# A change to a kernel

A Trainium2 kernel in Tile for eight cores. Each change is traced through the code before it is run; then its result is given, and at the end why.

## The reference

~~~python
import math
import jax, jax.numpy as jnp
from jax import lax
import numpy as np
D_MODEL = 1024
BATCH = 1
SEQ = 1024
DEPTH = 2
N_MIXERS = 2
EXPAND = 2
D_INNER = EXPAND * D_MODEL
CONF_KERNEL = 31
HEADDIM = 64
SSD_HEADS = D_INNER // HEADDIM
SSD_GROUPS = 4
D_STATE = 128
SSD_CONV = 5
CHUNK = 128
SSD_CONV_DIM = D_INNER + 2 * SSD_GROUPS * D_STATE
SSD_IN = D_INNER + SSD_CONV_DIM + 2 * SSD_HEADS
N_CONF_LAYERS = (DEPTH + 1) // 2
N_SSD_LAYERS = DEPTH // 2
EPS = 1e-5
kernel_name = "bidir_conformer_ssd_hybrid"
def rmsnorm(x, w):
    xf = x.astype(jnp.float32)
    y = xf * lax.rsqrt(jnp.mean(xf * xf, axis=-1, keepdims=True) + EPS)
    return (y * w.astype(jnp.float32)).astype(x.dtype)
def layernorm(x, w, b):
    xf = x.astype(jnp.float32)
    mu = jnp.mean(xf, axis=-1, keepdims=True)
    xc = xf - mu
    var = jnp.mean(xc * xc, axis=-1, keepdims=True)
    y = xc * lax.rsqrt(var + EPS)
    return (y * w.astype(jnp.float32) + b.astype(jnp.float32)).astype(x.dtype)
def dwconv_centred(x, w, b):
    width, ch = w.shape
    pad = (width - 1) // 2
    y = lax.conv_general_dilated(
        x, w[:, None, :].astype(x.dtype), window_strides=(1,), padding=[(pad, pad)],
        dimension_numbers=("NWC", "WIO", "NWC"), feature_group_count=ch)
    return y + b.astype(x.dtype)
def conformer_mixer(h, w_in, dw_w, dw_b, ln_w, ln_b, w_out):
    proj = h @ w_in
    v, g, z = jnp.split(proj, 3, axis=-1)
    u = v * jax.nn.sigmoid(g)
    u = dwconv_centred(u, dw_w, dw_b)
    u = layernorm(u, ln_w, ln_b)
    u = jax.nn.silu(u) * jax.nn.silu(z)
    return u @ w_out
def ssd_chunked(x, dt, A, B, C):
    in_dtype = x.dtype
    f32 = jnp.float32
    x, dt, A, B, C = (t.astype(f32) for t in (x, dt, A, B, C))
    b, s, H, P = x.shape
    G, N = B.shape[2], B.shape[3]
    hpg = H // G
    nc = s // CHUNK
    xdt = (x * dt[..., None]).reshape(b, nc, CHUNK, G, hpg, P)
    a = (dt * A).reshape(b, nc, CHUNK, G, hpg)
    a = jnp.transpose(a, (0, 3, 4, 1, 2))
    Bc = B.reshape(b, nc, CHUNK, G, N)
    Cc = C.reshape(b, nc, CHUNK, G, N)
    acs = jnp.cumsum(a, axis=-1)
    diff = acs[..., :, None] - acs[..., None, :]
    mask = jnp.tril(jnp.ones((CHUNK, CHUNK), dtype=bool))
    Lmat = jnp.where(mask, jnp.exp(jnp.where(mask, diff, 0.0)), 0.0)
    CB = jnp.einsum("bclgn,bcsgn->bgcls", Cc, Bc)
    M = CB[:, :, None] * Lmat
    y_diag = jnp.einsum("bghcls,bcsghp->bclghp", M, xdt)
    decay_states = jnp.exp(acs[..., -1:] - acs)
    states = jnp.einsum("bclgn,bghcl,bclghp->bcghpn", Bc, decay_states, xdt)
    chunk_decay = jnp.exp(acs[..., -1])
    def step(hstate, inp):
        dec, st = inp
        return hstate * dec[..., None, None] + st, hstate
    h0 = jnp.zeros((b, G, hpg, P, N), f32)
    _, state_in = lax.scan(step, h0, (jnp.moveaxis(chunk_decay, 3, 0), jnp.moveaxis(states, 1, 0)))
    state_in = jnp.moveaxis(state_in, 0, 1)
    y_off = jnp.einsum("bclgn,bcghpn,bghcl->bclghp", Cc, state_in, jnp.exp(acs))
    y = (y_diag + y_off).reshape(b, s, H, P)
    return y.astype(in_dtype)
def ssd_mixer(h, w_in, conv_w, conv_b, dt_bias, A_log, D_skip, norm_w, w_out):
    b, s, _ = h.shape
    proj = h @ w_in
    z = proj[..., :D_INNER]
    xBC = proj[..., D_INNER:D_INNER + SSD_CONV_DIM]
    dt_raw = proj[..., D_INNER + SSD_CONV_DIM:]
    xBC = jax.nn.silu(dwconv_centred(xBC, conv_w, conv_b))
    xs = xBC[..., :D_INNER].reshape(b, s, SSD_HEADS, HEADDIM)
    Bm = xBC[..., D_INNER:D_INNER + SSD_GROUPS * D_STATE].reshape(b, s, SSD_GROUPS, D_STATE)
    Cm = xBC[..., D_INNER + SSD_GROUPS * D_STATE:].reshape(b, s, SSD_GROUPS, D_STATE)
    dt = jax.nn.softplus(dt_raw.reshape(b, s, 2, SSD_HEADS).astype(jnp.float32)
                         + dt_bias.astype(jnp.float32))
    A = -jnp.exp(A_log.astype(jnp.float32))
    y_fwd = ssd_chunked(xs, dt[:, :, 0], A[0], Bm, Cm)
    flip = lambda t: jnp.flip(t, axis=1)
    y_bwd = flip(ssd_chunked(flip(xs), flip(dt[:, :, 1]), A[1], flip(Bm), flip(Cm)))
    y = y_fwd + y_bwd + xs * D_skip[:, None].astype(xs.dtype)
    y = y.reshape(b, s, D_INNER)
    y = rmsnorm(y * jax.nn.silu(z), norm_w)
    return y @ w_out
def setup_float32(seed: int = 0) -> dict:
    key = jax.random.key(0)
    ks = jax.random.split(key, 20)
    f32 = jnp.float32
    NC, NS = N_CONF_LAYERS, N_SSD_LAYERS
    x = jax.random.normal(ks[0], (BATCH, SEQ, D_MODEL), f32)
    norm_w = 1.0 + 0.02 * jax.random.normal(ks[1], (DEPTH, D_MODEL), f32)
    final_norm_w = 1.0 + 0.02 * jax.random.normal(ks[2], (D_MODEL,), f32)
    cm_w_in = jax.random.normal(ks[3], (NC, D_MODEL, 3 * D_INNER), f32) * D_MODEL ** -0.5
    cm_dw_w = jax.random.normal(ks[4], (NC, CONF_KERNEL, D_INNER), f32) * CONF_KERNEL ** -0.5
    cm_dw_b = 0.02 * jax.random.normal(ks[5], (NC, D_INNER), f32)
    cm_ln_w = 1.0 + 0.02 * jax.random.normal(ks[6], (NC, D_INNER), f32)
    cm_ln_b = 0.02 * jax.random.normal(ks[7], (NC, D_INNER), f32)
    cm_w_out = jax.random.normal(ks[8], (NC, D_INNER, D_MODEL), f32) * D_INNER ** -0.5
    ssd_w_in = jax.random.normal(ks[9], (NS, D_MODEL, SSD_IN), f32) * D_MODEL ** -0.5
    ssd_conv_w = jax.random.normal(ks[10], (NS, SSD_CONV, SSD_CONV_DIM), f32) * SSD_CONV ** -0.5
    ssd_conv_b = 0.02 * jax.random.normal(ks[11], (NS, SSD_CONV_DIM), f32)
    u = jax.random.uniform(ks[12], (NS, 2, SSD_HEADS), f32)
    dt0 = jnp.exp(u * (math.log(0.1) - math.log(0.001)) + math.log(0.001))
    ssd_dt_bias = dt0 + jnp.log(-jnp.expm1(-dt0))
    ssd_A_log = jnp.log(jax.random.uniform(ks[13], (NS, 2, SSD_HEADS), f32, 1.0, 16.0))
    ssd_D = 1.0 + 0.1 * jax.random.normal(ks[14], (NS, SSD_HEADS), f32)
    ssd_norm_w = 1.0 + 0.02 * jax.random.normal(ks[15], (NS, D_INNER), f32)
    ssd_w_out = jax.random.normal(ks[16], (NS, D_INNER, D_MODEL), f32) * D_INNER ** -0.5
    return {"x": x, "norm_w": norm_w, "final_norm_w": final_norm_w,
            "cm_w_in": cm_w_in, "cm_dw_w": cm_dw_w, "cm_dw_b": cm_dw_b,
            "cm_ln_w": cm_ln_w, "cm_ln_b": cm_ln_b, "cm_w_out": cm_w_out,
            "ssd_w_in": ssd_w_in, "ssd_conv_w": ssd_conv_w, "ssd_conv_b": ssd_conv_b,
            "ssd_dt_bias": ssd_dt_bias, "ssd_A_log": ssd_A_log, "ssd_D": ssd_D,
            "ssd_norm_w": ssd_norm_w, "ssd_w_out": ssd_w_out}
def reference_float32(x, norm_w, final_norm_w, cm_w_in, cm_dw_w, cm_dw_b, cm_ln_w, cm_ln_b, cm_w_out,
              ssd_w_in, ssd_conv_w, ssd_conv_b, ssd_dt_bias, ssd_A_log, ssd_D, ssd_norm_w, ssd_w_out):
    h = x
    for i in range(DEPTH):
        hn = rmsnorm(h, norm_w[i])
        j = i // N_MIXERS
        if i % N_MIXERS == 0:
            out = conformer_mixer(hn, cm_w_in[j], cm_dw_w[j], cm_dw_b[j], cm_ln_w[j], cm_ln_b[j], cm_w_out[j])
        else:
            out = ssd_mixer(hn, ssd_w_in[j], ssd_conv_w[j], ssd_conv_b[j], ssd_dt_bias[j], ssd_A_log[j],
                            ssd_D[j], ssd_norm_w[j], ssd_w_out[j])
        h = h + out
    return rmsnorm(h, final_norm_w)
_drawn_inputs = setup_float32
def setup_float32(seed=0):
    import zlib
    import numpy as np
    out = dict(_drawn_inputs(seed))
    spreads = {}
    factors = {'final_norm_w': 2.783,
     'cm_dw_b': 3.303,
     'cm_ln_w': 5.369,
     'cm_ln_b': 6.457,
     'ssd_conv_b': 2.683,
     'ssd_norm_w': 3.952}
    for name, (base, spread) in spreads.items():
        noise = np.random.default_rng([zlib.crc32(name.encode()), seed]).standard_normal(out[name].shape)
        drawn = base * np.exp(spread * noise) if base else spread * noise
        out[name] = __import__('jax').numpy.asarray(drawn.astype(out[name].dtype))
    for name, factor in factors.items():
        out[name] = (out[name] * factor).astype(out[name].dtype)
    return out
def setup_inputs():
    return {k: jnp.asarray(v).astype(jnp.bfloat16) for k, v in setup_float32(0).items()}
def reference(**inputs):
    out = reference_float32(**{k: v.astype(jnp.float32) for k, v in inputs.items()})
    return jax.tree.map(lambda v: v.astype(jnp.bfloat16), out)
~~~

## The kernel

This version passes the check below. Parts that the changes do not touch are left out, as marked.

~~~python
from contextlib import ExitStack
import concourse.bass as bass
from concourse import mybir
from concourse.replica_groups import PhysicalAddress, get_dma_mask_from_physical, logical_to_physical_core_id
BF = mybir.dt.bfloat16
F32 = mybir.dt.float32
ACT = mybir.ActivationFunctionType
ALU = mybir.AluOpType
ENG = mybir.EngineType
G = [list(range(8))]
EPS = 1e-5
def input_shard_spec():
    return {}
def kernel(tc, ins, outs):
    nc = tc.nc
    x = ins["x"][0]
    out = outs[0][0]
    sdma = nc.sync.dma_start
    gdma = nc.gpsimd.dma_start
    with (
        tc.sbuf_pool(name="const", bufs=1) as cp,
        tc.sbuf_pool(name="big", bufs=1) as bp,
        tc.sbuf_pool(name="work", bufs=2) as wp,
        tc.psum_pool(name="psum", bufs=1) as pp,
        tc.tile_pool(name="dram", bufs=1, space=bass.MemoryType.DRAM) as dp,
        ExitStack() as order,
    ):
        def k4(name, shape):
            return bp.tile(shape, BF, name=name, tag="k4", bufs=7)
        def k2(name, shape):
            return bp.tile(shape, BF, name=name, tag="k2", bufs=10)
        def k8(name, shape):
            return bp.tile(shape, BF, name=name, tag="k8", bufs=4)
        def ps_mm(name="mm"):
            return pp.tile([128, 512], F32, name=name, tag="mm", bufs=4)
        def ps_acc(name="acc"):
            return pp.tile([128, 512], F32, name=name, tag="acc", bufs=2)
        def ps_tp(name="tp"):
            return pp.tile([128, 1024], BF, name=name, tag="tp", bufs=2)
        man = {ENG.SP, ENG.PE, ENG.Activation, ENG.Pool}
        order.enter_context(tc.manual_schedule(engines=man | {ENG.DVE}))
# ... lines 42 to 54 left out
        dww = cp.tile([32, 256], BF, name="dww")
        nc.vector.memset(dww[:], 0.0)
        sdma(out=dww[0:31, :], in_=ins["cm_dw_w"][0][:, bass.ds(pid * 256, 256)])
        vec = cp.tile([38, 128], BF, name="vec")
# ... lines 59 to 69 left out
        rowb = cp.tile([128, 5, 4], BF, name="rowb")
# ... lines 71 to 73 left out
        warm = cp.tile([128, 512], BF, name="warm")
        nc.vector.memset(warm[:], 0.5)
        def keep_warm(n):
            ps = pp.tile([128, 512], F32, name="wps", tag="tp", bufs=2)
            for _ in range(n):
                nc.tensor.matmul(ps[:], lhsT=warm[:, 0:128], rhs=warm[:], start=True, stop=True)
        keep_warm(15)
        onesf = cp.tile([128, 128], F32, name="onesf")
        nc.gpsimd.memset(onesf[:], 1.0)
        identf = cp.tile([128, 128], F32, name="identf")
        nc.gpsimd.affine_select(out=identf[:], in_=onesf[:], compare_op=ALU.is_equal, fill=0.0, base=0,
                                pattern=[[-1, 128]], channel_multiplier=1)
        ident = cp.tile([128, 128], BF, name="ident")
        nc.vector.tensor_copy(out=ident[:], in_=identf[:])
        mhalf = cp.tile([128, 8], F32, name="mhalf")
        nc.gpsimd.memset(mhalf[:], -0.5)
        vecn = cp.tile([16, 128], BF, name="vecn")
        gdma(out=vecn[:], in_=ins["norm_w"].rearrange("l (k p) -> (l k) p", p=128))
        onemean = cp.tile([128, 1], BF, name="onemean")
        nc.vector.memset(onemean[:], 1.0 / 2048)
        onesb = cp.tile([128, 128], BF, name="onesb")
        nc.vector.memset(onesb[:], 1.0)
        hid = cp.tile([128, 32], BF, name="hid")
# ... lines 97 to 100 left out
        ss = cp.tile([128, 8], F32, name="ss")
        rs = cp.tile([128, 8], F32, name="rs")
        dgx = k2("dgx", [128, 8, 128])
        hnT = [k8(f"hnT{h}", [128, 8, 512]) for h in range(2)]
        def sq_x(i):
            nc.scalar.activation(out=junk[:], in_=xt[i][:, 0, :], func=ACT.Square, accum_out=ss[:, 2 * i:2 * i + 1])
            nc.vector.scalar_tensor_tensor(out=h1[:], in0=xt[i][:, 1, :], scalar=1.0, in1=xt[i][:, 1, :], op0=ALU.mult, op1=ALU.mult,
                                           accum_out=ss[:, 2 * i + 1:2 * i + 2])
        def fin_x(i):
            sl = slice(2 * i, 2 * i + 2)
            nc.vector.tensor_scalar(out=rs[:, sl], in0=ss[:, sl], scalar1=1.0 / 1024, scalar2=EPS, op0=ALU.mult, op1=ALU.add)
            nc.gpsimd.tensor_tensor(out=rs[:, sl], in0=rs[:, sl], in1=mhalf[:, 0:2], op=ALU.pow)
        def dg_x(i):
            for t in (2 * i, 2 * i + 1):
                nc.vector.tensor_scalar(out=dgx[:, t, :], in0=ident[:], scalar1=rs[:, t:t + 1], scalar2=None, op0=ALU.mult)
        junk = wp.tile([128, 1024], BF, name="junk", tag="junk", bufs=1)
        h1 = bp.tile([128, 1024], F32, name="h1")
        def xpose(half):
            for k in range(8):
                ps = ps_mm("tx")
                for t in range(4):
                    i = 4 * half + t
                    nc.tensor.matmul(ps[:, t * 128:(t + 1) * 128], lhsT=xt[i // 2][:, i % 2, k * 128:(k + 1) * 128],
                                     rhs=dgx[:, i, :], start=True, stop=True)
                if k % 2 == 0:
                    nc.vector.tensor_scalar(out=hnT[half][:, k, :], in0=ps[:], scalar1=vn[:, k:k + 1], scalar2=None, op0=ALU.mult)
                else:
                    nc.scalar.activation(out=hnT[half][:, k, :], in_=ps[:], func=ACT.Copy, scale=vn[:, k:k + 1])
        def proj(w, cb, half):
            ps = ps_mm()
            for k in range(8):
                nc.tensor.matmul(ps[:], lhsT=w[:, k, cb * 128:(cb + 1) * 128], rhs=hnT[half][:, k, :], start=(k == 0), stop=(k == 7))
            return ps
# ... lines 134 to 139 left out
        def glu(cb, half, between=None):
            pv = proj(wv[0], cb, half)
            if between:
                between()
            pg = proj(wv[1], cb, half)
            th = wp.tile([128, 512], BF, name="th", tag="th")
            nc.scalar.activation(out=th[:], in_=pg[:], func=ACT.Tanh, scale=0.5)
            nc.vector.scalar_tensor_tensor(out=upad[cb][:, 15 + half * 512:15 + half * 512 + 512], in0=th[:], scalar=1.0,
                                           in1=pv[:], op0=ALU.add, op1=ALU.mult)
# ... lines 149 to 156 left out
        vn = cp.tile([128, 16], F32, name="vn")
# ... lines 158 to 165 left out
        trile = cp.tile([128, 128], F32, name="trile")
        nc.gpsimd.affine_select(out=trile[:], in_=onesf[:], compare_op=ALU.is_ge, fill=0.0, base=0,
                                pattern=[[1, 128]], channel_multiplier=-1)
        trige = cp.tile([128, 128], F32, name="trige")
        nc.gpsimd.affine_select(out=trige[:], in_=onesf[:], compare_op=ALU.is_ge, fill=0.0, base=0,
                                pattern=[[-1, 128]], channel_multiplier=1)
        NEG = -1.0e30
        negm = cp.tile([128, 2, 128], BF, name="negm")
# ... lines 174 to 177 left out
        cst = cp.tile([16, 512], BF, name="cst")
        fzd = dp.tile([2, 33280], BF, name="fzd")
        gxd = dp.tile([8, 16, 128], BF, name="gxd")
        tsel = cp.tile([16, 2, 4], F32, name="tsel")
# ... lines 182 to 186 left out
        zt = wp.tile([128, 520], BF, name="zt", tag="E", bufs=4)
# ... lines 188 to 191 left out
        vc = cp.tile([128, 38], F32, name="vc")
# ... lines 193 to 197 left out
        dwT = cp.tile([128, 2, 32], BF, name="dwT")
        nc.vector.tensor_copy(out=dwT[:], in_=dps[:, 0:64].rearrange("p (a b) -> p a b", a=2))
        dwst = cp.tile([128, 2, 4, 8], BF, name="dwst")
# ... lines 201 to 204 left out
        wd = bp.tile([128, 2, 32, 32], BF, name="wd", tag="k5", bufs=1)
# ... lines 206 to 210 left out
        wo1 = bp.tile([128, 16, 1024], BF, name="wo1", tag="k32", bufs=1)
        wo1src = ins["cm_w_out"][0].rearrange("(k p) n -> p k n", p=128)
        usts = []
        def shift(cb):
            ust = k8(f"ust{cb}", [128, 4, 1032])
            ud = dp.tile([128, 1056], BF, name=f"ud{cb}")
            sdma(out=ud[:], in_=upad[cb][:])
            for q in range(4):
                sdma(out=ust[32 * q:32 * q + 32, :, :], in_=ud[:, 8 * q:8 * q + 1032].rearrange("(g c) t -> c g t", c=32))
            usts.append(ust)
        glu(0, 1)
        xown = bp.tile([128, 1024], BF, name="xown")
# ... lines 223 to 227 left out
        wbc = bp.tile([128, 8, 128], BF, name="wbc")
        sdma(out=wbc[:], in_=win2[:, :, bass.ds(grp * 128 + odd * 512 + 4096, 128)])
        wx = bp.tile([128, 8, 256], BF, name="wx")
# ... lines 231 to 235 left out
        wzd = bp.tile([128, 8, 264], BF, name="wzd")
# ... lines 237 to 242 left out
        order.enter_context(tc.manual_schedule(engines=man))
# ... lines 244 to 250 left out
        def zproj(cb, half):
            pz = proj(wv[2], cb, half)
            nc.scalar.activation(out=zs[cb][:, half * 4:half * 4 + 4, :], in_=pz[:].rearrange("p (s t) -> p s t", s=4), func=ACT.Silu)
        def conv31(cb):
            for half in range(2):
                ps = ps_acc("cv")
                for i in range(8):
                    for cg in range(4):
                        nc.tensor.matmul(ps[32 * cg:32 * cg + 32, :], lhsT=wd[:, cb, cg * 8 + i, :],
                                         rhs=usts[cb][:, cg, half * 512 + i:half * 512 + i + 512],
                                         start=(i == 0), stop=(i == 7), tile_position=(0, 32 * cg))
                nc.scalar.activation(out=us[cb][:, half * 4:half * 4 + 4, :], in_=ps[:].rearrange("p (s t) -> p s t", s=4),
                                     func=ACT.Identity, bias=vc[:, 18 + cb:19 + cb])
# ... lines 264 to 275 left out
        wo2 = bp.tile([128, 16, 1024], BF, name="wo2")
# ... lines 277 to 280 left out
        fnw = bp.tile([128, 1024], BF, name="fnw")
# ... lines 282 to 293 left out
        lst = cp.tile([128, 4], F32, name="lst")
# ... lines 295 to 299 left out
        dgl = cp.tile([128, 128], BF, name="dgl")
        nc.vector.tensor_scalar(out=dgl[:], in0=ident[:], scalar1=lst[:, 3:4], scalar2=None, op0=ALU.mult)
        mrc = cp.tile([128, 128], BF, name="mrc")
# ... lines 303 to 307 left out
        rstd = cp.tile([128, 128], BF, name="rstd")
# ... lines 309 to 311 left out
        mrow = cp.tile([128, 128], BF, name="mrow")
        nc.scalar.activation(out=mrow[:], in_=mrp[:, 0:128], func=ACT.Copy)
        gT = k4("gT", [128, 2, 8, 128])
        po = [ps_acc(f"po{n}") for n in range(2)]
        def ln_mm(cb, q):
            sl = slice(4 * q, 4 * q + 4)
            yt = wp.tile([128, 4, 128], BF, name="yt", tag="yt")
            nc.vector.tensor_tensor(out=yt[:], in0=ur[cb][:, sl, :], in1=rstd[:].unsqueeze(1).broadcast_to([128, 4, 128]), op=ALU.mult)
            ps = ps_mm("ln")
            for j in range(4):
                s = 2 * (4 * q + j) + cb
                reg = ps[:, j * 128:(j + 1) * 128]
                nc.tensor.matmul(reg, lhsT=dgw[:, s, :], rhs=yt[:, j, :], start=True, stop=False)
                nc.tensor.matmul(reg, lhsT=lnr[:, s * 128:(s + 1) * 128], rhs=mrow[:], start=False, stop=True)
            sg = wp.tile([128, 4, 128], BF, name="sg", tag="sg")
            nc.scalar.activation(out=sg[:], in_=ps[:].rearrange("p (a b) -> p a b", a=4), func=ACT.Silu)
            nc.vector.tensor_tensor(out=gT[:, cb, sl, :], in0=sg[:], in1=zr[cb][:, sl, :], op=ALU.mult)
        for cb in range(2):
            for q in range(2):
                ln_mm(cb, q)
        def wo_mm(n, i):
            cb, r = i // 8, i % 8
            nc.tensor.matmul(po[n][:], lhsT=gT[:, cb, r, :], rhs=wo1[:, 2 * r + cb, n * 512:(n + 1) * 512], start=(i == 0), stop=(i == 15))
        h1b = k2("h1b", [128, 1024])
        hs = [k2(f"hs{n}", [128, 4, 128]) for n in range(2)]
        sq = cp.tile([128, 2], F32, name="sq")
        def h1_out(n):
            ns = slice(n * 512, (n + 1) * 512)
            nc.vector.tensor_tensor(out=h1b[:, ns], in0=po[n][:], in1=xown[:, ns], op=ALU.add)
            nc.vector.tensor_tensor(out=h1[:, ns], in0=po[n][:], in1=xown[:, ns], op=ALU.add)
            nc.scalar.activation(out=junk[:, 0:512], in_=h1[:, ns], func=ACT.Square, accum_out=sq[:, n:n + 1])
        def h1_t(n):
            tp = ps_tp("tph")
            for k in range(4):
                nc.tensor.transpose(tp[:, k * 128:(k + 1) * 128], h1b[:, (4 * n + k) * 128:(4 * n + k + 1) * 128], ident[:])
            nc.vector.tensor_tensor(out=hs[n][:], in0=tp[:, 0:512].rearrange("p (k t) -> p k t", k=4),
                                    in1=vn[:, 8 + 4 * n:12 + 4 * n].unsqueeze(2).broadcast_to([128, 4, 128]), op=ALU.mult)
        for i in range(16):
            wo_mm(0, i)
        h1_out(0)
        for i in range(5):
            wo_mm(1, i)
        h1_t(0)
        for i in range(5, 16):
            wo_mm(1, i)
        h1_out(1)
        h1_t(1)
        rsm = cp.tile([128, 1], F32, name="rsm")
        nc.vector.tensor_tensor(out=rsm[:], in0=sq[:, 0:1], in1=sq[:, 1:2], op=ALU.add)
        nc.vector.tensor_scalar(out=rsm[:], in0=rsm[:], scalar1=1.0 / 1024, scalar2=EPS, op0=ALU.mult, op1=ALU.add)
        hr = [k8(f"hr{n}", [128, 8, 4, 128]) for n in range(2)]
        rsall = cp.tile([128, 8, 1], F32, name="rsall")
        rs1 = cp.tile([128, 1], F32, name="rs1")
        with tc.collective(replica_groups=G, shared_outs=[hr[0][:], hr[1][:], rsall[:]], sems=3) as cc:
            n0 = cc.remote_dma_broadcast_einops(hr[0][:], hs[0][:], remote_sem=cc.sems[0], repeat="R p k t -> S p R k t")
            n1 = cc.remote_dma_broadcast_einops(hr[1][:], hs[1][:], remote_sem=cc.sems[1], repeat="R p k t -> S p R k t")
            nc.gpsimd.tensor_tensor(out=rs1[:], in0=rsm[:], in1=mhalf[:, 0:1], op=ALU.pow)
            n2 = cc.remote_dma_broadcast_einops(rsall[:], rs1[:], remote_sem=cc.sems[2], repeat="R p f -> S p R f")
            cc.wait_inc(cc.sems[0], n0, acquire=[hr[0][:]])
            cc.wait_inc(cc.sems[1], n1, acquire=[hr[1][:]])
            cc.wait_inc(cc.sems[2], n2, acquire=[rsall[:]])
        rowf = cp.tile([128, 20], F32, name="rowf")
        nc.vector.tensor_copy(out=rowf[:], in_=rowb[:].rearrange("p a b -> p (a b)"))
        dg = bp.tile([128, 3, 5, 128], BF, name="dg", tag="k5", bufs=1)
# ... lines 376 to 379 left out
        DI = bp.tile([128, 4, 128], BF, name="DI")
# ... lines 381 to 389 left out
        nc.vector.memset(rawb[:, 1026:1028], 0.0)
        jb = [(half, ps_acc("pb")) for half in range(2)]
        def pj(job, n):
            half, ps = job
            for k in range(4):
                nc.tensor.matmul(ps[:], lhsT=wbc[:, 4 * n + k, :], rhs=hr[n][:, half * 4:half * 4 + 4, k, :],
                                 start=(n == 0 and k == 0), stop=(n == 1 and k == 3))
        dtr = cp.tile([128, 2, 8, 4], F32, name="dtr")
        def zmm(c, ps, n):
            for k in range(4):
                nc.tensor.matmul(ps[:, 0:264], lhsT=hr[n][:, c, k, :], rhs=wzd[:, 4 * n + k, :],
                                 start=(n == 0 and k == 0), stop=(n == 1 and k == 3))
        def zout(c, ps):
            nc.vector.scalar_tensor_tensor(out=dtr[:, :, c, :], in0=ps[:, 256:264].rearrange("p (d j) -> p d j", d=2),
                                           scalar=rsall[:, c, :], in1=rowf[:, 0:8].rearrange("p (d j) -> p d j", d=2), op0=ALU.mult, op1=ALU.add)
            nc.scalar.activation(out=zg[:, c, :], in_=ps[:, 0:256], func=ACT.Silu, scale=rsall[:, c, :])
        FX = [k8(f"FX{d}", [128, 8, 512]) for d in range(2)]
        GX = k4("GX", [128, 16, 128])
        for d in range(2):
            nc.gpsimd.memset(FX[d][:], 0.0)
        nc.gpsimd.memset(GX[:], 0.0)
        nc.gpsimd.memset(GX[0:16], 1.0)
# ... lines 412 to 419 left out
        def rsrow(half):
            pr = pp.tile([128, 512], F32, name="pr", tag="tp", bufs=2)
            for t in range(4):
                dr = wp.tile([128, 128], BF, name="dr", tag="dr", bufs=4)
                nc.vector.tensor_scalar(out=dr[:], in0=ident[:], scalar1=rsall[:, 4 * half + t, :], scalar2=None, op0=ALU.mult)
                nc.tensor.matmul(pr[:, t * 128:(t + 1) * 128], lhsT=onesb[:], rhs=dr[:], start=True, stop=True)
            nc.scalar.activation(out=rsb[:, half * 512:(half + 1) * 512], in_=pr[:], func=ACT.Copy)
        for c in range(4):
            zmm(c, pz[c], 1)
# ... lines 429 to 437 left out
        tmp = cp.tile([128, 64], F32, name="tmp")
        dtv = cp.tile([128, 64], F32, name="dtv")
        lndt = cp.tile([128, 64], F32, name="lndt")
        av = cp.tile([128, 64], F32, name="av")
        arow = cp.tile([128, 8], F32, name="arow")
        dum = cp.tile([128, 1], F32, name="dum")
        def v4(t):
            return t[:].rearrange("p (d c j) -> p d c j", d=2, c=8)
        nc.vector.scalar_tensor_tensor(out=tmp[:], in0=dt2, scalar=-1.0, in1=dt2, op0=ALU.mult, op1=ALU.min)
        nc.scalar.activation(out=arow[:], in_=rowf[:, 8:16], func=ACT.Exp)
        nc.scalar.activation(out=tmp[:], in_=tmp[:], func=ACT.Exp)
        nc.scalar.activation(out=tmp[:], in_=tmp[:], func=ACT.Ln, bias=1.0)
        nc.vector.scalar_tensor_tensor(out=dtv[:], in0=dt2, scalar=0.0, in1=tmp[:], op0=ALU.max, op1=ALU.add)
        nc.vector.tensor_scalar(out=arow[:], in0=arow[:], scalar1=-1.0, scalar2=None, op0=ALU.mult)
        for d in range(2):
            nc.vector.tensor_tensor(out=v4(av)[:, d], in0=v4(dtv)[:, d], in1=arow[:, 4 * d:4 * d + 4].unsqueeze(1).broadcast_to([128, 8, 4]), op=ALU.mult)
        nc.vector.tensor_scalar(out=tmp[:], in0=dtv[:], scalar1=1e-30, scalar2=None, op0=ALU.max)
        nc.scalar.activation(out=lndt[:], in_=tmp[:], func=ACT.Ln)
        for job in jb:
            pj(job, 1)
        for half, ps in jb:
            nc.vector.tensor_tensor(out=rawb[:, 2 + half * 512:514 + half * 512], in0=ps[:], in1=rsb[:, half * 512:(half + 1) * 512], op=ALU.mult)
        def xproj(b, half):
            ps = ps_mm("px")
            for k in range(8):
                nc.tensor.matmul(ps[:], lhsT=wx[:, k, b * 128:(b + 1) * 128], rhs=hr[k // 4][:, half * 4:half * 4 + 4, k % 4, :],
                                 start=(k == 0), stop=(k == 7))
            nc.vector.tensor_tensor(out=rawx[:, b, 2 + half * 512:514 + half * 512], in0=ps[:], in1=rsb[:, half * 512:(half + 1) * 512], op=ALU.mult)
        pf = ps_mm("pf")
        for d in range(2):
            nc.tensor.matmul(pf[:, 32 * d:32 * d + 32], lhsT=(trile if d == 0 else trige)[:], rhs=av[:, 32 * d:32 * d + 32], start=True, stop=True)
        pt = ps_mm("pt")
        nc.tensor.matmul(pt[:, 0:64], lhsT=onesf[:], rhs=av[:], start=True, stop=True)
        Fc = cp.tile([128, 64], F32, name="Fc")
        nc.vector.tensor_copy(out=Fc[:], in_=pf[:, 0:64])
        Gc = cp.tile([128, 64], F32, name="Gc")
        nc.vector.tensor_tensor(out=Gc[:], in0=lndt[:], in1=Fc[:], op=ALU.subtract)
        fhl = cp.tile([128, 2, 128], BF, name="fhl")
        for i, src in enumerate((Fc, Gc)):
            nc.vector.tensor_copy(out=fhl[:, i, 0:64], in_=src[:])
            nc.vector.tensor_tensor(out=fhl[:, i, 64:128], in0=src[:], in1=fhl[:, i, 0:64], op=ALU.subtract)
        wst = cp.tile([128, 64], F32, name="wst")
        nc.vector.tensor_tensor(out=wst[:], in0=pt[:, 0:64], in1=Gc[:], op=ALU.add)
        nc.scalar.activation(out=wst[:], in_=wst[:], func=ACT.Exp)
        dec = cp.tile([128, 64], F32, name="dec")
        nc.scalar.activation(out=dec[:], in_=pt[:, 0:64], func=ACT.Exp)
        expF = cp.tile([128, 64], F32, name="expF")
        nc.scalar.activation(out=expF[:], in_=Fc[:], func=ACT.Exp)
        xproj(0, 0)
        bown = k2("bown", [128, 1024])
        for half in range(2):
            ps = ps_acc("cv5")
            for t in range(5):
                nc.tensor.matmul(ps[:], lhsT=dg[:, 2, t, :], rhs=rawb[:, half * 512 + t:half * 512 + t + 512], start=(t == 0), stop=(t == 4))
            nc.scalar.activation(out=bown[:, half * 512:(half + 1) * 512], in_=ps[:], func=ACT.Silu, bias=vc[:, 20:21])
        late = bp.tile([128, 16, 1024], BF, name="late", tag="k32", bufs=1)
        bcT = k4("bcT", [128, 2, 1024])
        Hin = late[:, 8:12, :].rearrange("p a (b d e) -> p (a b) d e", b=2, d=2)
        Mall = late[:, 12:16, :].rearrange("p a (b t) -> p (a b) t", b=2)
        for d in range(2):
            nc.gpsimd.memset(Hin[:, 0 if d == 0 else 7, d, :], 0.0)
        with tc.collective(replica_groups=G, shared_outs=[bcT[:]], sems=1, alternate_barrier_sems=True) as cc:
            for arm in tc.SwitchCoreId([ENG.Pool], n=128):
                for to in (arm.logical ^ 1, int(arm.logical)):
                    phys = logical_to_physical_core_id(to, arm.node_id_4)
# ... lines 503 to 506 left out
        xch = k4("xch", [128, 2, 1024])
        def convx(b, half):
            ps = ps_acc("cv5x")
            for t in range(5):
                nc.tensor.matmul(ps[:], lhsT=dg[:, b, t, :], rhs=rawx[:, b, half * 512 + t:half * 512 + t + 512], start=(t == 0), stop=(t == 4))
            nc.scalar.activation(out=xch[:, b, half * 512:(half + 1) * 512], in_=ps[:], func=ACT.Silu, bias=vc[:, 36 + b:37 + b])
        ptr = ps_tp("ptr")
        for i in range(2):
            nc.tensor.transpose(ptr[:, i * 128:(i + 1) * 128], fhl[:, i, :], ident[:])
        FG = cp.tile([128, 2, 128], BF, name="FG")
# ... lines 517 to 521 left out
        for d in range(2):
            for q in range(2):
                sdma(out=FX[d][4 * q:4 * q + 4], in_=fzd[q, 0:32768].rearrange("(h c n) -> h c n", h=4, n=512)[:, 8 * d:8 * d + 8, :])
            if d == 0:
                sdma(out=GX[8:16, :, :], in_=gxd[:])
        xproj(0, 1)
        xproj(1, 0)
        xproj(1, 1)
        xtm = k4("xtm", [128, 8, 256])
        btm = k2("btm", [128, 8, 128])
        cbs = k2("cbs", [128, 8, 128])
        xw = [k4(f"xw{d}", [128, 8, 4, 64]) for d in range(2)]
        def expo(c):
            Ed = []
            for d in range(2):
                pD = ps_mm("pD")
                nc.tensor.matmul(pD[:], lhsT=ident[:], rhs=negm[:, d, :].unsqueeze(1).broadcast_to([128, 4, 128]), start=True, stop=False)
                nc.tensor.matmul(pD[:], lhsT=GX[:, 8 * d + c, :], rhs=FX[d][:, c, :], start=False, stop=True)
                E = wp.tile([128, 512], BF, name="E", tag="E", bufs=4)
                nc.scalar.activation(out=E[:], in_=pD[:], func=ACT.Exp)
                Ed.append(E)
            nc.vector.tensor_tensor(out=Mall[:, c], in0=Ed[0][:], in1=Ed[1][:], op=ALU.add)
        def cbmm(half):
            pcb = pp.tile([128, 512], F32, name="pcb", tag="tp", bufs=2)
            for i in range(4):
                cs = slice((4 * half + i) * 128, (4 * half + i + 1) * 128)
                nc.tensor.matmul(pcb[:, i * 128:(i + 1) * 128], lhsT=bcT[:, 0, cs], rhs=bcT[:, 1, cs], start=True, stop=True)
            nc.scalar.activation(out=cbs[:, 4 * half:4 * half + 4, :], in_=pcb[:].rearrange("p (a t) -> p a t", a=4), func=ACT.Copy)
        def mmul(c):
            M = Mall[:, c].rearrange("p (h t) -> p h t", h=4)
            nc.vector.tensor_tensor(out=M, in0=M, in1=cbs[:, c, :].unsqueeze(1).broadcast_to([128, 4, 128]), op=ALU.mult)
        def xtr(half):
            tpx = ps_tp("tpx")
            for i in range(4):
                c = 4 * half + i
                for b in range(2):
                    o = i * 256 + b * 128
                    nc.tensor.transpose(tpx[:, o:o + 128], xch[:, b, c * 128:(c + 1) * 128], ident[:])
            nc.vector.tensor_copy(out=xtm[:, 4 * half:4 * half + 4, :], in_=tpx[:].rearrange("p (c f) -> p c f", c=4))
        def xw_fwd(lo, hi):
            nc.vector.tensor_tensor(out=xw[0][:, lo:hi].rearrange("p c h e -> p (c h) e"), in0=xtm[:, lo:hi, :].rearrange("p c (h e) -> p (c h) e", h=4),
                                    in1=wst[:, 4 * lo:4 * hi].unsqueeze(2).broadcast_to([128, 4 * (hi - lo), 64]), op=ALU.mult)
        def xw_bwd(c):
            o = 32 + 4 * c
            nc.gpsimd.tensor_tensor(out=xw[1][:, c], in0=xtm[:, c, :].rearrange("p (h e) -> p h e", h=4),
                                    in1=wst[:, o:o + 4].unsqueeze(2).broadcast_to([128, 4, 64]), op=ALU.mult)
        sbw = [bp.tile([128, 256], BF, name=f"sbw{i}", tag="sbw", bufs=3) for i in range(7)]
        def state(step):
            ps = ps_acc("sS")
            for d in range(2):
                c = step if d == 0 else 7 - step
                nc.tensor.matmul(ps[:, d * 256:(d + 1) * 256], lhsT=btm[:, c, :], rhs=xw[d][:, c].rearrange("p h e -> p (h e)"), start=True, stop=True)
            for d, eng in ((0, nc.vector), (1, nc.gpsimd)):
                c = step if d == 0 else 7 - step
                cn = c + 1 if d == 0 else c - 1
                o = 32 * d + 4 * c
                src = ps[:, d * 256:(d + 1) * 256]
                if step == 0:
                    nc.scalar.activation(out=Hin[:, cn, d, :], in_=src, func=ACT.Copy)
                    continue
                if d == 1:
                    nc.scalar.activation(out=sbw[step][:], in_=src, func=ACT.Copy)
                    src = sbw[step][:]
                dh = wp.tile([128, 256], BF, name=f"dh{d}", tag=f"dh{d}", bufs=1)
                eng.tensor_tensor(out=dh[:].rearrange("p (h e) -> p h e", h=4), in0=Hin[:, c, d, :].rearrange("p (h e) -> p h e", h=4),
                                  in1=dec[:, o:o + 4].unsqueeze(2).broadcast_to([128, 4, 64]), op=ALU.mult)
                eng.tensor_tensor(out=Hin[:, cn, d, :], in0=dh[:], in1=src, op=ALU.add)
        ysd = k4("ysd", [128, 8, 2, 128])
        ysum = cp.tile([128, 8], F32, name="ysum")
        def outp(c):
            cs = slice(c * 128, (c + 1) * 128)
            M = Mall[:, c].rearrange("p (h t) -> p h t", h=4)
            pyo = ps_mm("pyo")
            nc.tensor.matmul(pyo[:], lhsT=bcT[:, 1, cs], rhs=Hin[:, c].rearrange("p d e -> p (d e)"), start=True, stop=True)
            pyd = ps_acc("pyd")
            for h in range(4):
                hs_ = slice(h * 64, (h + 1) * 64)
                nc.tensor.matmul(pyd[:, hs_], lhsT=DI[:, h, :], rhs=xtm[:, c, hs_], start=True, stop=False)
                nc.tensor.matmul(pyd[:, hs_], lhsT=M[:, h, :], rhs=xtm[:, c, hs_], start=False, stop=True)
            yo = wp.tile([128, 2, 4, 64], F32, name="yo", tag="yo")
            nc.vector.tensor_tensor(out=yo[:], in0=pyo[:].rearrange("p (d h e) -> p d h e", d=2, h=4),
                                    in1=v4(expF)[:, :, c, :].unsqueeze(3).broadcast_to([128, 2, 4, 64]), op=ALU.mult)
            y2 = wp.tile([128, 256], F32, name="y2", tag="y2")
            nc.gpsimd.tensor_tensor(out=y2[:], in0=yo[:, 0].rearrange("p h e -> p (h e)"), in1=yo[:, 1].rearrange("p h e -> p (h e)"), op=ALU.add)
            y3 = wp.tile([128, 256], BF, name="y3", tag="y3")
            nc.vector.tensor_tensor(out=y3[:], in0=y2[:], in1=pyd[:, 0:256], op=ALU.add)
            yg = wp.tile([128, 256], BF, name="yg", tag="yg", bufs=4)
            nc.vector.tensor_tensor(out=yg[:], in0=y3[:], in1=zg[:, c, :], op=ALU.mult)
            return yg
        def ytr(c, yg):
            jk = wp.tile([128, 256], BF, name="jk", tag="jk", bufs=1)
            nc.scalar.activation(out=jk[:], in_=yg[:], func=ACT.Square, accum_out=ysum[:, c:c + 1])
            pyt = ps_tp("pyt")
            for b in range(2):
                nc.tensor.transpose(pyt[:, b * 128:(b + 1) * 128], yg[:, b * 128:(b + 1) * 128], ident[:])
            for b in range(2):
                nc.scalar.activation(out=ysd[:, c, b, :], in_=pyt[:, b * 128:(b + 1) * 128], func=ACT.Copy, scale=snw[:, b:b + 1])
        pend = []
        def out_step(c):
            pend.append((c, outp(c)))
        def fin_step(c):
            assert pend[0][0] == c
            ytr(*pend.pop(0))
        convx(0, 0)
        convx(1, 0)
        convx(0, 1)
        xtr(0)
        convx(1, 1)
        nc.scalar.activation(out=dum[:], in_=onesf[:, 0:1], func=ACT.Exp)
        xw_fwd(0, 4)
        tpb = ps_tp("tpb")
        for c in range(8):
            nc.tensor.transpose(tpb[:, c * 128:(c + 1) * 128], bcT[:, 0, c * 128:(c + 1) * 128], ident[:])
        nc.vector.tensor_copy(out=btm[:], in_=tpb[:].rearrange("p (c t) -> p c t", c=8))
        expo(3)
        xtr(1)
        for c in (7, 6):
            xw_bwd(c)
        xw_fwd(4, 7)
        cbmm(0)
        expo(4)
        ops = {"S": state, "E": expo, "M": mmul, "O": out_step, "F": fin_step, "W": xw_bwd, "C": cbmm}
        for op in "S0 W5 M3 S1 W4 C1 E2 S2 W3 M4 E5 S3 W2 M2 O3 S4 W1 E1 M5 O4 S5 E6 M1 F3 O2 S6 F4 M6 O5 E0 F2 M0 O1 E7 F5 M7 O6 F1 O0 F6 O7 F0 F7".split():
            ops[op[0]](int(op[1]))
        yr = k4("yr", [128, 8, 2, 128])
        ysr = cp.tile([128, 8], F32, name="ysr")
        with tc.collective(replica_groups=G, shared_outs=[yr[:], ysr[:]], sems=2) as cc:
            n0 = cc.remote_dma_broadcast_einops(yr[:], ysd[:], remote_sem=cc.sems[0], rearrange="R p S c t -> S p R c t")
            n1 = cc.remote_dma_broadcast_einops(ysr[:].unsqueeze(2), ysum[:].unsqueeze(2), remote_sem=cc.sems[1], rearrange="R p S t -> S p R t")
            cc.wait_inc(cc.sems[0], n0, acquire=[yr[:]])
            cc.wait_inc(cc.sems[1], n1, acquire=[ysr[:]])
        yrf = yr[:].rearrange("p r c t -> p (r c) t")
        po = [ps_acc(f"pq{n}") for n in range(2)]
        for n in range(2):
            for s in range(16):
                nc.tensor.matmul(po[n][:], lhsT=yrf[:, s, :], rhs=wo2[:, s, n * 512:(n + 1) * 512], start=(s == 0), stop=(s == 15))
        t2 = cp.tile([128, 4], F32, name="t2")
        nc.vector.reduce_sum(out=t2[:, 0:1], in_=ysr[:], axis=mybir.AxisListType.X)
        nc.vector.tensor_scalar(out=t2[:, 0:1], in0=t2[:, 0:1], scalar1=1.0 / 2048, scalar2=EPS, op0=ALU.mult, op1=ALU.add)
        nc.gpsimd.tensor_tensor(out=t2[:, 1:2], in0=t2[:, 0:1], in1=mhalf[:, 0:1], op=ALU.pow)
        sq3 = cp.tile([128, 2], F32, name="sq3")
        hw = bp.tile([128, 512], F32, name="hw", tag="k2", bufs=10)
        ob = k2("ob", [128, 1024])
        for n in range(2):
            ns = slice(n * 512, (n + 1) * 512)
            nc.vector.scalar_tensor_tensor(out=h1[:, ns], in0=po[n][:], scalar=t2[:, 1:2], in1=h1[:, ns], op0=ALU.mult, op1=ALU.add)
            nc.scalar.activation(out=junk[:, 0:512], in_=h1[:, ns], func=ACT.Square, accum_out=sq3[:, n:n + 1])
            if n == 0:
                nc.gpsimd.tensor_tensor(out=hw[:], in0=h1[:, ns], in1=fnw[:, ns], op=ALU.mult)
        nc.vector.tensor_tensor(out=t2[:, 2:3], in0=sq3[:, 0:1], in1=sq3[:, 1:2], op=ALU.add)
        nc.vector.tensor_scalar(out=t2[:, 2:3], in0=t2[:, 2:3], scalar1=1.0 / 1024, scalar2=EPS, op0=ALU.mult, op1=ALU.add)
        nc.gpsimd.tensor_tensor(out=t2[:, 3:4], in0=t2[:, 2:3], in1=mhalf[:, 0:1], op=ALU.pow)
        nc.vector.scalar_tensor_tensor(out=ob[:, 512:1024], in0=h1[:, 512:1024], scalar=t2[:, 3:4], in1=fnw[:, 512:1024], op0=ALU.mult, op1=ALU.mult)
        nc.scalar.activation(out=ob[:, 0:512], in_=hw[:], func=ACT.Copy, scale=t2[:, 3:4])
        oa = late[:, 8:11, :]
        oc = [late[:, 11 + 2 * n:13 + 2 * n, :].rearrange("p a (b f) -> p (a b) f", b=2) for n in range(2)]
        sdma(out=out[0:128, :], in_=ob[:])
        with tc.collective(replica_groups=G, shared_outs=[oa, oc[0], oc[1]], sems=3) as cc:
            for step in range(3):
                for arm in tc.SwitchCoreId([ENG.Pool], n=128):
                    me = arm.logical % 8
                    peers = [logical_to_physical_core_id(arm.logical - me + r, arm.node_id_4) for r in range(8)]
                    masks = [get_dma_mask_from_physical(p, peers[0]) for p in peers]
                    to = PhysicalAddress.from_phys(peers[0], node_id=arm.node_id_4)
                    dest = dict(remote_sem=cc.sems[step], pid=to.pnc, routing_id=to.rid, dma_engine_mask=masks[me])
                    mine = range(1, 4) if step == 0 else range(4, 8)
                    if me == 0:
                        if step == 0:
                            cc.wait_entry_barrier(synchronizes=[oa])
                        cc.wait_inc(cc.sems[step], sum(masks[r].bit_count() for r in mine), acquire=[oa if step == 0 else oc[step - 1]])
                    elif me in mine:
                        if step == 0:
                            cc.remote_dma(oa[:, me - 1, :], ob[:], **dest)
                        else:
                            cc.remote_dma(oc[step - 1][:, me - 4, :], ob[:, (step - 1) * 512:step * 512], **dest)
                    elif step == 0:
                        cc.wait_entry_barrier(synchronizes=[oa])
                if step == 0:
                    sdma(out=out[128:512, :].rearrange("(r p) f -> p r f", p=128), in_=oa)
                else:
                    sdma(out=out[512:1024, (step - 1) * 512:step * 512].rearrange("(r p) f -> p r f", p=128), in_=oc[step - 1])
~~~

## The check

Each version is built for the chip and then run in the instruction-level simulator with its race detector on. The run must end, and the outputs must be finite and agree with the reference within bounds. A version can fail by a data race, a semaphore race, a deadlock, NaN or inf, wrong values, a read of memory that it has not written, or a refusal by the build. The simulator fills memory that was never written with NaN and refuses most reads of bytes that still belong to an earlier tile. Tile gives a tile its slot at its first write; tiles of one tag take their slots in the order in which the code first writes them, while other ready work may be reordered; a deadlock over slots is found when the kernel is built. The race detector takes semaphore waits and drains, with what follows from them, as order. Queue order serves between TensorE's matmuls and transposes, except in the row-tile case below; on another engine it does not order a compute instruction's write after an earlier compute instruction's read, whatever the distance. It also counts as data races, when nothing orders them, two engines on one PSUM bank and 32-partition quadrant, reads included; two matmuls from different row tiles of one tiling mode into one bank and quadrant; and two Pool instructions in which different Q7 cores both read or both write the same 16 partitions, the cores being counted from each operand's start partition. A wait on an engine's compute instruction covers its earlier compute instructions. Most reads of SBUF or PSUM bytes last written under another tensor's name are refused, padding included.

## Change 1, to the kernel above

~~~diff
--- before.py
+++ after.py
@@ -356,6 +356,7 @@
             wo_mm(1, i)
         h1_out(1)
         h1_t(1)
+        keep_warm(12)
         rsm = cp.tile([128, 1], F32, name="rsm")
         nc.vector.tensor_tensor(out=rsm[:], in0=sq[:, 0:1], in1=sq[:, 1:2], op=ALU.add)
         nc.vector.tensor_scalar(out=rsm[:], in0=rsm[:], scalar1=1.0 / 1024, scalar2=EPS, op0=ALU.mult, op1=ALU.add)
@@ -463,6 +464,7 @@
                 nc.tensor.matmul(ps[:], lhsT=wx[:, k, b * 128:(b + 1) * 128], rhs=hr[k // 4][:, half * 4:half * 4 + 4, k % 4, :],
                                  start=(k == 0), stop=(k == 7))
             nc.vector.tensor_tensor(out=rawx[:, b, 2 + half * 512:514 + half * 512], in0=ps[:], in1=rsb[:, half * 512:(half + 1) * 512], op=ALU.mult)
+        xproj(0, 0)
         pf = ps_mm("pf")
         for d in range(2):
             nc.tensor.matmul(pf[:, 32 * d:32 * d + 32], lhsT=(trile if d == 0 else trige)[:], rhs=av[:, 32 * d:32 * d + 32], start=True, stop=True)
@@ -483,7 +485,6 @@
         nc.scalar.activation(out=dec[:], in_=pt[:, 0:64], func=ACT.Exp)
         expF = cp.tile([128, 64], F32, name="expF")
         nc.scalar.activation(out=expF[:], in_=Fc[:], func=ACT.Exp)
-        xproj(0, 0)
         bown = k2("bown", [128, 1024])
         for half in range(2):
             ps = ps_acc("cv5")
@@ -531,6 +532,7 @@
         btm = k2("btm", [128, 8, 128])
         cbs = k2("cbs", [128, 8, 128])
         xw = [k4(f"xw{d}", [128, 8, 4, 64]) for d in range(2)]
+        Es = {}
         def expo(c):
             Ed = []
             for d in range(2):
@@ -540,7 +542,9 @@
                 E = wp.tile([128, 512], BF, name="E", tag="E", bufs=4)
                 nc.scalar.activation(out=E[:], in_=pD[:], func=ACT.Exp)
                 Ed.append(E)
-            nc.vector.tensor_tensor(out=Mall[:, c], in0=Ed[0][:], in1=Ed[1][:], op=ALU.add)
+            Es[c] = Ed
+        def madd(c):
+            nc.vector.tensor_tensor(out=Mall[:, c], in0=Es[c][0][:], in1=Es[c][1][:], op=ALU.add)
         def cbmm(half):
             pcb = pp.tile([128, 512], F32, name="pcb", tag="tp", bufs=2)
             for i in range(4):
@@ -566,28 +570,31 @@
             nc.gpsimd.tensor_tensor(out=xw[1][:, c], in0=xtm[:, c, :].rearrange("p (h e) -> p h e", h=4),
                                     in1=wst[:, o:o + 4].unsqueeze(2).broadcast_to([128, 4, 64]), op=ALU.mult)
         sbw = [bp.tile([128, 256], BF, name=f"sbw{i}", tag="sbw", bufs=3) for i in range(7)]
+        Sps = {}
         def state(step):
-            ps = ps_acc("sS")
-            for d in range(2):
+            ps = Sps[step] = ps_acc("sS")
+            for d in (1, 0):
                 c = step if d == 0 else 7 - step
                 nc.tensor.matmul(ps[:, d * 256:(d + 1) * 256], lhsT=btm[:, c, :], rhs=xw[d][:, c].rearrange("p h e -> p (h e)"), start=True, stop=True)
-            for d, eng in ((0, nc.vector), (1, nc.gpsimd)):
-                c = step if d == 0 else 7 - step
-                cn = c + 1 if d == 0 else c - 1
-                o = 32 * d + 4 * c
-                src = ps[:, d * 256:(d + 1) * 256]
-                if step == 0:
-                    nc.scalar.activation(out=Hin[:, cn, d, :], in_=src, func=ACT.Copy)
-                    continue
-                if d == 1:
-                    nc.scalar.activation(out=sbw[step][:], in_=src, func=ACT.Copy)
-                    src = sbw[step][:]
-                dh = wp.tile([128, 256], BF, name=f"dh{d}", tag=f"dh{d}", bufs=1)
-                eng.tensor_tensor(out=dh[:].rearrange("p (h e) -> p h e", h=4), in0=Hin[:, c, d, :].rearrange("p (h e) -> p h e", h=4),
-                                  in1=dec[:, o:o + 4].unsqueeze(2).broadcast_to([128, 4, 64]), op=ALU.mult)
-                eng.tensor_tensor(out=Hin[:, cn, d, :], in0=dh[:], in1=src, op=ALU.add)
+            nc.scalar.activation(out=Hin[:, 6, 1, :] if step == 0 else sbw[step][:], in_=ps[:, 256:512], func=ACT.Copy)
+        def chain(step, d):
+            eng = nc.vector if d == 0 else nc.gpsimd
+            c = step if d == 0 else 7 - step
+            cn = c + 1 if d == 0 else c - 1
+            o = 32 * d + 4 * c
+            if step == 0:
+                if d == 0:
+                    nc.vector.tensor_copy(out=Hin[:, 1, 0, :], in_=Sps[0][:, 0:256])
+                return
+            dh = wp.tile([128, 256], BF, name=f"dh{d}", tag=f"dh{d}", bufs=1)
+            eng.tensor_tensor(out=dh[:].rearrange("p (h e) -> p h e", h=4), in0=Hin[:, c, d, :].rearrange("p (h e) -> p h e", h=4),
+                              in1=dec[:, o:o + 4].unsqueeze(2).broadcast_to([128, 4, 64]), op=ALU.mult)
+            eng.tensor_tensor(out=Hin[:, cn, d, :], in0=dh[:], in1=Sps[step][:, 0:256] if d == 0 else sbw[step][:], op=ALU.add)
         ysd = k4("ysd", [128, 8, 2, 128])
         ysum = cp.tile([128, 8], F32, name="ysum")
+        Ops, Y2, YG = {}, {}, {}
+        SEQ = """S0 E4 H0 S1 A3 B1 H1 S2 M3 B2 H2 E2 A4 S3 B3 M4 H3 O3 E5 S4 Y3 B4 H4 O4 A2 Y4 M2 S5 Z3 B5 H5 E1 Z4 A5 O5 F3 M5 Y5 S6 B6 H6
+               F4 O2 E6 A1 Y2 Z5 M1 F5 O1 E0 Z2 A6 Y1 M6 F2 O6 E7 Z1 A0 Y6 M0 F1 O0 Z6 A7 Y0 M7 F6 O7 Z0 Y7 F0 Z7 F7"""
         def outp(c):
             cs = slice(c * 128, (c + 1) * 128)
             M = Mall[:, c].rearrange("p (h t) -> p h t", h=4)
@@ -598,17 +605,20 @@
                 hs_ = slice(h * 64, (h + 1) * 64)
                 nc.tensor.matmul(pyd[:, hs_], lhsT=DI[:, h, :], rhs=xtm[:, c, hs_], start=True, stop=False)
                 nc.tensor.matmul(pyd[:, hs_], lhsT=M[:, h, :], rhs=xtm[:, c, hs_], start=False, stop=True)
+            Ops[c] = (pyo, pyd)
+        def yoff(c):
             yo = wp.tile([128, 2, 4, 64], F32, name="yo", tag="yo")
-            nc.vector.tensor_tensor(out=yo[:], in0=pyo[:].rearrange("p (d h e) -> p d h e", d=2, h=4),
+            nc.vector.tensor_tensor(out=yo[:], in0=Ops[c][0][:].rearrange("p (d h e) -> p d h e", d=2, h=4),
                                     in1=v4(expF)[:, :, c, :].unsqueeze(3).broadcast_to([128, 2, 4, 64]), op=ALU.mult)
-            y2 = wp.tile([128, 256], F32, name="y2", tag="y2")
+            y2 = Y2[c] = wp.tile([128, 256], F32, name="y2", tag="y2")
             nc.gpsimd.tensor_tensor(out=y2[:], in0=yo[:, 0].rearrange("p h e -> p (h e)"), in1=yo[:, 1].rearrange("p h e -> p (h e)"), op=ALU.add)
+        def yfin(c):
             y3 = wp.tile([128, 256], BF, name="y3", tag="y3")
-            nc.vector.tensor_tensor(out=y3[:], in0=y2[:], in1=pyd[:, 0:256], op=ALU.add)
-            yg = wp.tile([128, 256], BF, name="yg", tag="yg", bufs=4)
+            nc.vector.tensor_tensor(out=y3[:], in0=Y2[c][:], in1=Ops[c][1][:, 0:256], op=ALU.add)
+            yg = YG[c] = wp.tile([128, 256], BF, name="yg", tag="yg", bufs=4)
             nc.vector.tensor_tensor(out=yg[:], in0=y3[:], in1=zg[:, c, :], op=ALU.mult)
-            return yg
-        def ytr(c, yg):
+        def ytr(c):
+            yg = YG[c]
             jk = wp.tile([128, 256], BF, name="jk", tag="jk", bufs=1)
             nc.scalar.activation(out=jk[:], in_=yg[:], func=ACT.Square, accum_out=ysum[:, c:c + 1])
             pyt = ps_tp("pyt")
@@ -616,32 +626,31 @@
                 nc.tensor.transpose(pyt[:, b * 128:(b + 1) * 128], yg[:, b * 128:(b + 1) * 128], ident[:])
             for b in range(2):
                 nc.scalar.activation(out=ysd[:, c, b, :], in_=pyt[:, b * 128:(b + 1) * 128], func=ACT.Copy, scale=snw[:, b:b + 1])
-        pend = []
-        def out_step(c):
-            pend.append((c, outp(c)))
-        def fin_step(c):
-            assert pend[0][0] == c
-            ytr(*pend.pop(0))
-        convx(0, 0)
-        convx(1, 0)
-        convx(0, 1)
-        xtr(0)
-        convx(1, 1)
-        nc.scalar.activation(out=dum[:], in_=onesf[:, 0:1], func=ACT.Exp)
-        xw_fwd(0, 4)
+        order.close()
+        order.enter_context(tc.manual_schedule(engines=man | {ENG.DVE}))
         tpb = ps_tp("tpb")
         for c in range(8):
             nc.tensor.transpose(tpb[:, c * 128:(c + 1) * 128], bcT[:, 0, c * 128:(c + 1) * 128], ident[:])
         nc.vector.tensor_copy(out=btm[:], in_=tpb[:].rearrange("p (c t) -> p c t", c=8))
-        expo(3)
+        cbmm(0)
+        cbmm(1)
+        convx(0, 1)
+        convx(1, 1)
+        convx(0, 0)
         xtr(1)
-        for c in (7, 6):
+        convx(1, 0)
+        nc.scalar.activation(out=dum[:], in_=onesf[:, 0:1], func=ACT.Exp)
+        for c in (7, 6, 5, 4):
             xw_bwd(c)
         xw_fwd(4, 7)
-        cbmm(0)
-        expo(4)
-        ops = {"S": state, "E": expo, "M": mmul, "O": out_step, "F": fin_step, "W": xw_bwd, "C": cbmm}
-        for op in "S0 W5 M3 S1 W4 C1 E2 S2 W3 M4 E5 S3 W2 M2 O3 S4 W1 E1 M5 O4 S5 E6 M1 F3 O2 S6 F4 M6 O5 E0 F2 M0 O1 E7 F5 M7 O6 F1 O0 F6 O7 F0 F7".split():
+        expo(3)
+        xtr(0)
+        xw_fwd(0, 4)
+        for c in (3, 2, 1):
+            xw_bwd(c)
+        ops = {"S": state, "E": expo, "A": madd, "M": mmul, "O": outp, "Y": yoff, "Z": yfin, "F": ytr,
+               "H": lambda i: chain(i, 0), "B": lambda i: chain(i, 1)}
+        for op in SEQ.split():
             ops[op[0]](int(op[1]))
         yr = k4("yr", [128, 8, 2, 128])
         ysr = cp.tile([128, 8], F32, name="ysr")
@@ -650,6 +659,7 @@
             n1 = cc.remote_dma_broadcast_einops(ysr[:].unsqueeze(2), ysum[:].unsqueeze(2), remote_sem=cc.sems[1], rearrange="R p S t -> S p R t")
             cc.wait_inc(cc.sems[0], n0, acquire=[yr[:]])
             cc.wait_inc(cc.sems[1], n1, acquire=[ysr[:]])
+        keep_warm(14)
         yrf = yr[:].rearrange("p r c t -> p (r c) t")
         po = [ps_acc(f"pq{n}") for n in range(2)]
         for n in range(2):
~~~

### Trace

1. Hunks, in order.
 - `keep_warm(12)` after `h1_t(1)`: one `wps` tile, PSUM tag `tp`, two bufs.
 - `xproj(0, 0)` moves ahead of `pf`/`pt`: tag `mm`, `rawx`, reads `rsb`, `wx`, `hr`.
 - `expo` loses its add, which becomes `madd`: `E` tag (4 bufs), `Mall`.
 - `state` splits into matmuls plus a ScalarE copy, and `chain(step, d)`: `acc` (2), `sbw` (3), `dh0`/`dh1` (1), `Hin`.
 - `outp` splits into `outp`, `yoff`, `yfin`: `mm`, `acc`, `yo`, `y2`, `y3`, `yg`. `ytr` reads `YG`.
 - `pend` and its assert go. `order.close()` is followed by manual order with DVE included. The preamble is reordered and the op string becomes `SEQ`.
 - `keep_warm(14)` after the exchange of `yr` and `ysr`: tag `tp`.

2. Does `keep_warm(12)` block or collide? Its `wps` follows the two `tph` tiles of `h1_t`. The first is freed by the DVE write of `hs[0]`, already issued. Each matmul is `start=True, stop=True` over [128, 512] fp32, exactly one bank, and nothing reads it. The next `tp` tile is written by TensorE too, in queue order. `keep_warm(14)` follows the last `pyt` tiles, each freed by ScalarE copies in `ytr`. Both close.

3. `xproj(0, 0)` earlier: is every operand written? `rsb` half 0 is already read by the `rawb` multiplication above it, so its producer precedes. `hr[0]` and `hr[1]` were read by `pj`. The tag order changes from pf, pt, px to px, pf, pt. px is freed by the DVE `tensor_tensor` into `rawx`, which depends on none of pf or pt, so no slot wait closes on itself.

4. `order.close()` unwinds the entered context, and the stack object then takes another `enter_context`; Python permits that. How the builder treats the boundary is not visible, but nothing printed objects.

5. Preamble. `tpb` reads `bcT` after its exchange. `cbmm(0)` and `cbmm(1)` write `cbs[:, 0:4]` and `cbs[:, 4:8]`, both before any `mmul`. `convx(0, 1)` and `convx(1, 1)` fill `xch` columns 512:1024, and `xtr(1)` reads chunks 4..7, those columns. `convx(0, 0)` reads `rawx` up to column 515, past 514, so it needs `xproj(0, 1)`, which precedes it. `xw_bwd` 7..4 and `xw_fwd(4, 7)` read `xtm[4:8]` after `xtr(1)`; `xw_fwd(0, 4)` and `xw_bwd` 3, 2, 1 come after `xtr(0)`. `state(0)` needs chunks 0 and 7, `state(6)` chunks 6 and 1; all are written.

6. Slots of `acc`, two. First trips: S0, S1, S2 each find the tile two back freed by H0, H1. O3 needs S2 freed: H2 is earlier. S4 needs S3 freed: H3 is earlier. O4 needs S4 freed: H4 is earlier. At S5 the live tiles are O3 and O4, and `Z3` is written after `S5`. Is that a cycle? PE stalls at S5 and ScalarE behind its copy. DVE up to Z3 holds Y4 and M2, fed by earlier PE and ScalarE work; Z3 also wants Pool's `y2` of chunk 3, queued before B5. None needs S5, so Z3 runs and S5 proceeds. O5 uses S5's slot after H5; S6 uses O4's after Z4; O2 follows H6; O1 follows Z5; O6 follows Z2; O0 follows Z1; O7 follows Z6. No deadlock.

7. Slots of `E`, four. E3 and E4 fill them; A3 precedes E2; A4 precedes E5; A2 precedes E1; A5 precedes E6; A1 precedes E0; A6 precedes E7. `mm`: at most two `pyo` beside two `pD`, for example Y3 precedes O4. `y2`: Y3, Y4, then Z3 before Y5, Z4 before Y2, Z5 before Y1, Z2 before Y6, Z1 before Y0, Z6 before Y7. `yg`: F3, F4 and F5 keep it below four. `sbw`: S4 needs B1's release, earlier. All fit.

8. Two readers of one bank: ScalarE copies `ps[:, 256:512]` while H reads `Sps[step][:, 0:256]` on DVE. The Trainium skill's PSUM page says ScalarE read against VectorE read collides even at disjoint columns. Both go through one tile, so Tile serialises this same-bank pair of engines; the DVE read is traced after the copy and waits. The matmuls into the two column ranges are each `start=True, stop=True`, so cleared bits of the other half do no harm. `chain` for d=1 uses `sbw`, so Pool never touches PSUM.

9. Recurrence. H0 writes `Hin[:, 1, 0]`, S0 writes `Hin[:, 6, 1]`. B1 has c=6, cn=5; B3 has c=4, cn=3; H2 gives `Hin[:, 3, 0]`. O3 therefore has both halves (H2, B3). O4 has H3 and B2. O5 has H4 and B1. O2 has H1 and B4; O6 has H5 and S0; O1 has H0 and B5; O0 has the memset and B6; O7 has H6 and the memset. Correct throughout.

10. `Mall` must pass E, A, M, then O for each chunk, since `outp` reads `M[:, h, :]` as the finished product CB·L. Reading `SEQ` chunk by chunk:
 - 3: E before the string, A3, M3, O3.
 - 4: E4, A4, M4, O4.
 - 2: E2, A2, M2, O2.
 - 5: the string reads `E1 Z4 A5 O5 F3 M5 Y5`. O5 is called before M5.
 - 1: A1, M1, O1. 6: A6, M6, O6. 0: A0, M0, O0. 7: A7, M7, O7.
 Chunk 5 alone is out of order.

11. Does anything restore chunk 5? Dependencies follow the trace: O5's four `lhsT=M[:, h, :]` matmuls read `Mall[:, 5]` as written by `madd(5)`, `Ed[0] + Ed[1]`, without the factor `cbs[:, 5, :]`. `mmul(5)` is then a write after that read: it waits for the matmuls and multiplies bytes that nobody reads again. `yfin(5)` takes `Ops[5][1]`, already computed. So there is no race, no unwritten byte and no stall.

12. Size of the error: the reference has `M = CB[:, :, None] * Lmat`; here the diagonal block of chunk 5 uses `Lmat` times dt with CB replaced by 1. CB is a dot product over 128 state entries of SiLU outputs, varying by position. The values stay finite, as the exponentials are the same ones used elsewhere. Rows 640 to 767 lose their proper intra-chunk term on every core, and the gated RMS norm does not cancel a changed direction. The error reaches `out` through `wo2`.

13. Weighing: slots, PSUM banks, first writes and the recurrence close. The remaining finding is certain on every schedule: `O5` precedes `M5`. The forecast is that the run ends with finite outputs that differ from the reference in the rows of chunk 5.

Verdict before the run: it gives wrong values (chance of passing: 3 in 100).

### Result

The version gave wrong values.

~~~text
AssertionError: relative error 1.349204e-01 > 2e-2
assert 0.1349203575336284 < 0.02
~~~

## Trying a fix

Step 10 found this fault. The relative error of 0.1349 against the 0.02 limit fits chunk 5, whose `O5` reads `Mall[:, 5]` before `M5` multiplies it by `cbs[:, 5, :]`. The repair must place `M5` between `A5` and `O5`; every other chunk already has that order.

~~~diff
--- before.py
+++ after.py
@@ -594,5 +594,5 @@
         ysum = cp.tile([128, 8], F32, name="ysum")
         Ops, Y2, YG = {}, {}, {}
-        SEQ = """S0 E4 H0 S1 A3 B1 H1 S2 M3 B2 H2 E2 A4 S3 B3 M4 H3 O3 E5 S4 Y3 B4 H4 O4 A2 Y4 M2 S5 Z3 B5 H5 E1 Z4 A5 O5 F3 M5 Y5 S6 B6 H6
+        SEQ = """S0 E4 H0 S1 A3 B1 H1 S2 M3 B2 H2 E2 A4 S3 B3 M4 H3 O3 E5 S4 Y3 B4 H4 O4 A2 Y4 M2 S5 Z3 B5 H5 E1 Z4 A5 M5 O5 F3 Y5 S6 B6 H6
                F4 O2 E6 A1 Y2 Z5 M1 F5 O1 E0 Z2 A6 Y1 M6 F2 O6 E7 Z1 A0 Y6 M0 F1 O0 Z6 A7 Y0 M7 F6 O7 Z0 Y7 F0 Z7 F7"""
         def outp(c):
~~~

With `A5 M5 O5`, the chunk 5 matmuls read the finished product. `M5` needs only `A5` and `cbmm(1)`, both earlier, so TensorE waiting for it closes no cycle. No tile is added, and the order of first writes in `acc`, `mm` and `tp` stays the same; `Y5` still follows `O5`. The remaining risk is a second numeric slip hidden behind the first, which the other chunks' order and the state recurrence do not suggest. Chance of passing: 94 in 100.

The patched version passed the check.

The run confirms that moving `M5` ahead of `O5` cures the fault, and no second one showed within the check's bounds; the patched version was not run on a chip. Nothing of the change is taken back. The `O5` matmuls that read `M`, and the `F3` transposes queued behind them, now wait for the DVE multiply. The printed `SEQ` shows no other place to mend.

## Why change 1 failed

Dependencies follow the order in which the code is traced, so a consumer traced before an in-place update reads the unfinished product, and the late update is merely an ordered write after a read. The rule comes from the code and from how Tile records accesses. A chip would compute the same wrong block, because every access involved is ordered.

Before the change the op string had `M5 O4 S5` well ahead of `O5`. Only that order protected these lines: the assert on `pend` checked that O and F agree, not that M precedes O.

The trace in hindsight. Step 10 decided the case, and its list recounts as stated. Step 11 holds too: the multiply is ordered after the matmuls, so no race could show the fault. The `Hin` pairs of step 9 and the slot counts of step 7 recount as stated. Step 6 names the wrong releases for the first trips: S0 and S1 take slots of `cv5x` tiles, freed by the ScalarE reads in `convx`, while H0 and the ScalarE copy of S0 free the slot that S2 takes. The slots still close, as do the later ones it lists.

Step 4 rested on unseen builder behaviour at `order.close()` and, for how many contexts were still open, on left-out lines; step 3 rested on the call of `rsrow` in left-out lines. The first run reached a value comparison, which settles that the build accepted the `order.close()` boundary and that S5 waiting on Z3 is no deadlock. The patched version passed with both unchanged, and with the ScalarE and DVE reads of one bank left as they were, so those reads were ordered.

To carry over. When a hand-written schedule string splits one step into several and reorders them, check for each index that every in-place update of a buffer comes before its consumer: dependency tracking orders accesses as traced and cannot tell a half-finished product from a finished one.
